# A change to a kernel

A Trainium2 kernel in raw Bass. Each change is traced through the code before it is run; then its result is given, and at the end why.

## The inputs

From the reference program:

~~~python
D_MODEL = 1024
BATCH = 1
SEQ = 1024
DEPTH = 1
D_MIX = D_MODEL
SB_HEADS = 8
HEAD_DIM = 64
SB_WIDTH = SB_HEADS * HEAD_DIM
CONV_GROUPS = 8
CONV_WIDTH = D_MIX - SB_WIDTH
CONV_K = 3
SB_BLOCK = 128
N_KEYS = 128
N_EXPERTS = N_KEYS * N_KEYS
PEER_HEADS = 8
PEER_DK = 256
D_HALF = PEER_DK // 2
PEER_TOPK = 16
PEER_CHUNK = 128
EPS = 1e-6
kernel_name = "hymba_sb_conv_peer_block"
_drawn_inputs = setup_inputs
def setup_inputs(seed: int = 0) -> dict:
    key = jax.random.key(seed)
    ks = jax.random.split(key, 14)
    f32 = jnp.float32
    nrm = lambda k, shape, s: jax.random.normal(k, shape, f32) * s
    gain = lambda k, shape: 1.0 + 0.02 * jax.random.normal(k, shape, f32)
    return {
        "x": jax.random.normal(ks[0], (BATCH, SEQ, D_MODEL), f32),
        "mix_norm_g": gain(ks[1], (DEPTH, D_MODEL)),
        "w_in": nrm(ks[2], (DEPTH, D_MODEL, 3 * SB_WIDTH + 3 * CONV_WIDTH), D_MODEL ** -0.5),
        "conv_w": nrm(ks[3], (DEPTH, CONV_K, CONV_WIDTH), 0.5),
        "conv_b": nrm(ks[4], (DEPTH, CONV_WIDTH), 0.02),
        "attn_out_g": gain(ks[5], (DEPTH, SB_WIDTH)),
        "conv_out_g": gain(ks[6], (DEPTH, CONV_WIDTH)),
        "w_out": nrm(ks[7], (DEPTH, D_MIX, D_MODEL), D_MIX ** -0.5),
        "ffn_norm_g": gain(ks[8], (DEPTH, D_MODEL)),
        "peer_wq": nrm(ks[9], (DEPTH, D_MODEL, PEER_HEADS * PEER_DK), D_MODEL ** -0.5),
        "peer_keys": nrm(ks[10], (DEPTH, 2, PEER_HEADS, N_KEYS, D_HALF), D_HALF ** -0.5),
        "peer_u": nrm(ks[11], (DEPTH, N_EXPERTS, D_MODEL), D_MODEL ** -0.5),
        "peer_v": nrm(ks[12], (DEPTH, N_EXPERTS, D_MODEL), 0.5),
        "final_norm_g": gain(ks[13], (D_MODEL,)),
    }
def setup_inputs(seed=0):
    import zlib
    import numpy as np
    out = dict(_drawn_inputs(seed))
    spreads = {}
    factors = {}
    for name, (base, spread) in spreads.items():
        noise = np.random.default_rng([zlib.crc32(name.encode()), seed]).standard_normal(out[name].shape)
        drawn = base * np.exp(spread * noise) if base else spread * noise
        out[name] = __import__('jax').numpy.asarray(drawn.astype(out[name].dtype))
    for name, factor in factors.items():
        out[name] = (out[name] * factor).astype(out[name].dtype)
    return out
~~~

## The kernel

This version passes the check below. Parts that the changes do not touch are left out, as marked.

~~~python
from contextlib import ExitStack
import concourse.bass as bass
from concourse import mybir
F32 = mybir.dt.float32
BF16 = mybir.dt.bfloat16
U32 = mybir.dt.uint32
ALU = mybir.AluOpType
ACT = mybir.ActivationFunctionType
AX_X = mybir.AxisListType.X
P = 128
EPS = 1e-6
EXP_SET, GELU_SET = "natural_log_exp_and_others", "gelu_apprx_tanh_and_others"
LOWEST = -3.0e38
MASKED = -1.0e30
D = 1024
KD = D // P
S = 1024
CHUNKS = S // P
BATCHES = [[0], [1, 2], [3, 4, 5], [6, 7]]
TMAX = max(len(b) for b in BATCHES) * P
HEADS, DH = 8, 64
W = HEADS * DH
JW = W // P
PH, TOPK, NKEYS = 8, 16, 128
LISTS = 2 * PH
SLOTS = PH * TOPK
EARLY_PARTS = 1
PARTS = 3
BODIES = SLOTS // 8
RING = 8
FOURS = 2
PE_COLS = 512
BANKS = 6
WSLOTS = 8
KEYS_STAY = 2
KEEP = 4
FULL_ROWS = 8
def group_of(c):
    return 4 if c < FOURS else 2
def lap_of(c):
    return RING // group_of(c)
def groups_of(c):
    return SLOTS // group_of(c)
def groups_ahead(c):
    return sum(groups_of(k) for k in range(c))
def proj_tiles():
    return [(kind, j) for j in range(JW) for kind in ("k", "q", "v", "hc", "gc", "gb")]
def att_blocks(c):
    return [(c, half, b) for half in range(2) for b in range(c, -1, -1)]
def heads_per_search(bi):
    return 2 if bi == 0 else 4
def search(at, k, c, h):
    at(k, "dve", "pair_sums", c, h)
    at(k, "dve", "top_pairs", c, h, 0)
    if heads_per_search(batch_of(c)) == 4:
        at(k + 1, "dve", "top_pairs", c, h, 2)
    at(k + 2, "dve", "gate_start", c, h)
    at(k + 2, "act", "gate_exp", c, h)
    for half in range(2):
        at(k + 2, "act", "spread", c, h, half)
    at(k + 3, "dve", "look_up", c, h)
    at(k + 4, "dve", "experts", c, h)
def front_steps(bi):
    chunks = BATCHES[bi]
    steps = {}
    def at(k, eng, *phase):
        steps.setdefault(k, []).append((eng, *phase))
    k = 0
    for c in chunks:
        at(k, "sp", "load_x", c)
        at(k, "act", "norm_x", c)
        at(k + 1, "pe", "turn_h", c)
        at(k + 2, "act", "store_h", c)
        k += 2
    k += 1
    for i, (kind, j) in enumerate(proj_tiles()):
        at(k, "pe", "proj", bi, i)
        if kind == "gc":
            at(k + 2, "dve", "gate_h", bi, j)
            at(k + 3, "act", "conv_tap2", bi, j)
        elif kind == "gb":
            at(k + 3, "dve", "conv_taps", bi, j)
        else:
            at(k + 2, "act", "store_proj", bi, i)
        k += 1
    k += 3
    if bi > 0:
        at(k, "sp", "load_x_again", chunks[0])
    done = k
    for c in chunks:
        for m in att_blocks(c):
            at(k, "pe", "att_z", m)
            at(k + 1, "act", "att_log", m)
            at(k + 2, "dve", "att_soft", m)
            at(k + 3, "pe", "att_suffix", m)
            if m[2] > 0:
                at(k + 4, "dve", "att_carry", m)
            at(k + 4, "act", "att_exp", m)
            at(k + 5, "pe", "att_out", m)
            k += 1
        d = max(k + 5, done)
        if c > chunks[0]:
            at(d, "sp", "load_x_again", c)
        at(d, "act", "square_mix", c)
        at(d + 1, "dve", "gain_mix", c)
        at(d + 1, "pe", "sum_mix", c)
        at(d + 1, "act", "root_mix", c)
        at(d + 2, "pe", "out_proj", c, 0)
        at(d + 3, "dve", "add_mix", c, 0)
        at(d + 3, "pe", "out_proj", c, 1)
        at(d + 4, "dve", "add_mix", c, 1)
        at(d + 5, "act", "square_x2", c)
        if bi > 0:
            d += 2
        at(d + 6, "dve", "norm_x2", c)
        at(d + 6, "sp", "spill", c)
        at(d + 7, "pe", "turn_xn", c)
        at(d + 8, "act", "store_xn", c)
        done = d + 9
        k = max(k, d - 5)
    k = max(k, done)
    if bi >= KEYS_STAY:
        at(k, "sp", "load_keys", bi)
    hs = heads_per_search(bi)
    for t in range(LISTS):
        at(k, "pe", "query", bi, t)
        at(k + 2, "act", "store_query", bi, t)
        at(k + 3, "pe", "key_scores", bi, t)
        at(k + 4, "dve", "top_keys", bi, t)
        k += 1
        if bi == 0 and (t + 1) % (2 * hs) == 0:
            search(at, k + 4, chunks[0], t // 2 + 1 - hs)
    if bi > 0:
        k += 4
        for c in chunks:
            for h in range(0, PH, hs):
                search(at, k, c, h)
                k += 4
    return [steps[i] for i in sorted(steps)]
COST = {"gate_h": 0.9, "conv_taps": 1.6, "att_soft": 0.8, "att_carry": 0.6, "gain_mix": 1.2, "add_mix": 1.3,
        "norm_x2": 1.2, "top_keys": 3.5, "pair_sums": 1.2, "top_pairs": 3.5, "gate_start": 0.8, "look_up": 3.8, "spread": 1.0,
        "experts": 0.8, "proj": 2.6, "att_z": 0.5, "att_suffix": 1.0, "att_out": 0.5, "out_proj": 3.5,
        "query": 2.6, "key_scores": 0.4, "turn_h": 1.0, "turn_xn": 1.0, "att_log": 1.8, "att_exp": 0.5,
        "norm_x": 3.0, "store_h": 3.0, "square_x2": 4.0, "store_xn": 2.0, "square_mix": 3.5, "root_mix": 1.5}
LONG_STEP = 2.0
BY_TOKENS = ("proj", "query", "key_scores", "top_keys", "gate_h", "conv_taps")
def timeline():
    out = []
    def phases(step):
        return [("front", *ph) for ph in step]
    def weight(bi, step):
        time = {"dve": 0.0, "pe": 0.0, "act": 0.0, "sp": 0.0}
        for eng, name, *_ in step:
            scale = len(BATCHES[bi]) * P / TMAX if name in BY_TOKENS else 1.0
            time[eng] += COST.get(name, 0.3) * scale
        return 0.15 + max(time["dve"] / 2.3, time["pe"] / 2.9, time["act"] / 3.5)
    early, known, chunk0 = 0, 0, [(g, part) for g in range(groups_of(0)) for part in range(PARTS)]
    def dve_time(step):
        return sum(COST.get(name, 0.0) for eng, name, *_ in step if eng == "dve")
    for step in front_steps(0):
        out += phases(step)
        if known:
            for _ in range(EARLY_PARTS):
                if chunk0[early][0] < known:
                    out.append(("group", 0, *chunk0[early]))
                    early += 1
        for eng, name, *args in step:
            if name == "experts":
                if not known:
                    out.append(("front", "sp", "load_chunk", 0))
                known = (args[1] + heads_per_search(0)) * TOPK // group_of(0)
    steps = {bi: front_steps(bi) for bi in range(1, len(BATCHES))}
    total = {bi: sum(weight(bi, s) for s in st) for bi, st in steps.items()}
    span = {bi: (BATCHES[bi - 1][0], BATCHES[bi][0]) for bi in steps}
    spent = dict.fromkeys(steps, 0.0)
    nxt = dict.fromkeys(steps, 0)
    for c in range(CHUNKS):
        busy = next((bi for bi, (a, b) in span.items() if a <= c < b), None)
        if busy is None:
            out.append(("body", c, 0, 1))
            if c > 0:
                out += [("front", "sp", "load_final_gain", c - 1), ("front", "act", "final_root", c - 1),
                        ("front", "dve", "final_scale", c - 1), ("front", "sp", "store_y", c - 1)]
            if c + 1 < CHUNKS:
                out.append(("front", "sp", "load_chunk", c + 1))
            out.append(("body", c, 1, BODIES - 2))
            out.append(("body", c, BODIES - 1, 1))
        else:
            a, b = span[busy]
            ahead = early * group_of(0) if a == 0 else 0
            for g in range(groups_of(c)):
                for part in range(PARTS):
                    done = (c - a) * SLOTS * PARTS + (g * PARTS + part + 1) * group_of(c) - ahead
                    if done <= 0:
                        continue
                    out.append(("group", c, g, part))
                    goal = total[busy] * (done + 0.01) / ((b - a) * SLOTS * PARTS - ahead)
                    while nxt[busy] < len(steps[busy]) and spent[busy] < goal:
# ... lines 199 to 202 left out
                        nxt[busy] += 1
                if g == (groups_of(c) // 4 if c + 1 < b else groups_of(c) * 7 // 8):
                    out.append(("front", "sp", "load_chunk", c + 1))
                if g == 0 and c > 0:
# ... lines 207 to 218 left out
def wide_groups(line):
    start = {}
    for b in range(1, len(BATCHES)):
        c = BATCHES[b][0] - 1
        found = line.index(("front", "dve", "pair_sums", BATCHES[b][0], 0))
        start[c] = min(g for g in range(groups_of(c)) if ("group", c, g, 0) in line[found:])
    return start
def narrow_groups(line):
    found = set()
    for b in range(1, len(BATCHES)):
        first = line.index(("front", "pe", "proj", b, 0))
        last = line.index(("front", "pe", "out_proj", BATCHES[b][-1], 1))
        if len(BATCHES[b]) <= len(BATCHES[b - 1]):
            continue
        found |= {ph[1:3] for ph in line[first:last] if ph[0] == "group" and ph[3] == 0}
    return found
EXP_STEPS = ("norm_x", "att_log", "att_exp", "root_mix", "square_x2", "gate_exp", "final_root")
def batch_of(c):
    return next(i for i, b in enumerate(BATCHES) if c in b)
def bank_uses(name, args):
    if name in ("turn_h", "turn_xn"):
        return [(name, args[0], i) for i in range(2)]
    if name in ("proj", "query", "key_scores"):
        return [(name, *args)]
    if name == "att_z":
        return [("att", args[0])]
    if name == "sum_mix":
        return [("sum", args[0])]
    if name == "out_proj":
        return [("out", *args, part) for part in range(2)]
    return []
# ... lines 250 to 271 left out
def build(nc, x, w_in, w_out, wq, keys, uv, cols_in, g_ffn, g_fin, out):
# ... lines 273 to 276 left out
    use_no, bank_no, before, freed_by, free_count = {}, {}, {}, {}, {"act": 0, "dve": 0}
    turns, holder = {"all": 0, "att": 0, "mix": 0}, {}
    for eng, name, *args in phases:
        for u in bank_uses(name, args):
            use_no[u] = len(use_no)
            pool_of = "att" if u[0] == "att" else "mix" if u[0] in ("sum", "out", "turn_xn") else "all"
            choice = {"all": range(BANKS), "att": range(2, BANKS), "mix": range(2)}[pool_of]
            bank_no[u] = choice[turns[pool_of] % len(choice)]
# ... lines 285 to 291 left out
    n_tiles = per_batch * len(BATCHES)
    loads = [(name, *args) for _, name, *args in phases if name in ("load_x", "load_x_again")]
    x_loads = {what: i + 1 for i, what in enumerate(loads)}
    searches = [(args[0], args[1]) for _, name, *args in phases if name == "experts"]
    search_no = {what: i + 1 for i, what in enumerate(searches)}
    def found(c, h):
        hs = heads_per_search(batch_of(c))
        return search_no[(c, h // hs * hs)]
    wt_proj = lambda bi, i: bi * per_batch + i
# ... lines 301 to 305 left out
    with ExitStack() as ctx:
        def sb(name, shape, dt=F32):
            return ctx.enter_context(nc.sbuf_tensor(name, shape, dt))
        def sem(name):
            return ctx.enter_context(nc.semaphore(name))
# ... lines 311 to 347 left out
        g_w = sb("g_w", [P, RING])
        gs = sb("gs", [P, 3, PH])
        hflat = hT[:, :, :].rearrange("p k t -> p (k t)")
        oflat = ocT[:, :, :].rearrange("p k t -> p (k t)")
        xbflat = xb[:, :, :].rearrange("p a d -> p (a d)")
        keys_home = vN[:, CHUNKS // 2:, :].rearrange("p c n -> p (c n)")
        key_dst = keys_home.rearrange("p (t n) -> p t n", t=LISTS)
        hcs = lb[:, 0, :]
        cu = rs[:, 0:TMAX + 2]
        ct = ab[:, 0, :]
        qt_tile = lambda t: qT[:, t % 2, :]
        def tk(c, half, what, h=None):
            lc = BATCHES[batch_of(c)].index(c)
            o = lc * 4 * SLOTS + (2 * half + what) * SLOTS
            v = oflat[:, o:o + SLOTS]
            if h is not None:
                v = v[:, h * TOPK:(h + 1) * TOPK]
            return v
        NPAIR = FULL_ROWS * TOPK + TOPK - FULL_ROWS
        REGION = 4 * TOPK * TOPK
        left_pairs = lb[:, :, :].rearrange("p a t -> p (a t)")
        n4 = 4 * TOPK
        best, pos = srch[:, 0:n4], srch[:, n4:2 * n4].bitcast(U32)
        pos_ab = srch[:, 2 * n4:4 * n4].bitcast(U32)
        pos_f = srch[:, 4 * n4:5 * n4].bitcast(BF16)
        idx_f = srch[:, 5 * n4:6 * n4].bitcast(BF16)
        num = srch[:, 6 * n4:8 * n4]
        gdif, gexp = srch[:, 8 * n4:9 * n4], srch[:, 9 * n4:10 * n4]
        def big(c):
            if c == 0:
                return xn[:, 1, :], acc[:, 1, :]
            return hflat[:, 0:REGION], hflat[:, REGION:2 * REGION]
        vacc = ctx.enter_context(nc.psum_tensor("vacc", [P, PE_COLS], F32))
        banks = [ctx.enter_context(nc.psum_tensor(f"bank{i}", [P, 512], F32)) for i in range(BANKS)]
        o_ps = ctx.enter_context(nc.psum_tensor("o_ps", [P, 512], F32))
        bank = lambda u: banks[bank_no[u]]
        x2_d = nc.dram_tensor("x2_scratch", (CHUNKS, P, D), F32).ap()
        xn_d = nc.dram_tensor("xn_scratch", (CHUNKS, P, D), F32).ap()
        s_const = sem("s_const")
        s_keyload = sem("s_keyload")
        s_keysin = sem("s_keysin")
        s_pool0 = sem("s_pool0")
        s_pool = sem("s_pool")
        s_tail0 = sem("s_tail0")
        s_x = sem("s_x")
        s_ss = sem("s_ss")
        s_hn = sem("s_hn")
        s_w = [sem(f"s_w{i}") for i in range(WSLOTS)]
        s_full = sem("s_full")
        s_act_free = sem("s_act_free")
        s_dve_free = sem("s_dve_free")
        s_u = sem("s_u")
        s_tap2 = sem("s_tap2")
        s_cv = sem("s_cv")
# ... lines 402 to 418 left out
        s_spread = sem("s_spread")
        s_exp = sem("s_exp")
        s_chunk = [sem(f"s_chunk{i}") for i in range(2)]
        s_idx = sem("s_idx")
# ... lines 423 to 436 left out
        N_SMALL = 8
        def lc_of(c):
            return BATCHES[batch_of(c)].index(c)
        def span(c):
            return slice(lc_of(c) * P, (lc_of(c) + 1) * P)
        def is_wide(c, i, q):
            return c in wide_from and lap_of(c) * i + q >= wide_from[c]
        def pe_slots(c, i, q):
            is_narrow = isinstance(i, int) and (c, lap_of(c) * i + q) in narrow
            return group_of(c) // 2 if is_narrow else group_of(c)
        def group_no(c, i, q):
            return i * lap_of(c) + (groups_ahead(c) + q)
        def slot_no(c, i, q):
            return i * RING + (c * SLOTS + q * group_of(c))
        def diags_ahead(c, i, q):
            g = lap_of(c) * i + q if isinstance(i, int) else SLOTS
            return slot_no(c, i, q) - sum(group_of(e[0]) // 2 for e in narrow if e < (c, g))
        def gather_line(eng_group, eng_front, me):
            for kind, *rest in line:
# ... lines 456 to 460 left out
                elif kind == "group":
                    c, g, part = rest
                    eng_group(c, g // lap_of(c), g % lap_of(c), part, g == 0, g == groups_of(c) - 1)
                else:
                    c, first, count = rest
                    if count == 1:
                        for q in range(lap_of(c)):
                            for part in range(PARTS):
                                eng_group(c, first, q, part, first == 0 and q == 0,
                                          first == BODIES - 1 and q == lap_of(c) - 1)
                    else:
                        yield c, first, count
        @block.sync
        def _(sp):
            sp.dma_start(cols[:, :], cols_in).then_inc(s_const, 16)
            state = {"x": 0, "w": 0}
            def last_use(n):
                bi, i = divmod(n, per_batch)
                if i < len(proj_tiles()):
                    return ("proj", bi, i)
                if i < len(proj_tiles()) + KD:
                    return ("out", BATCHES[bi][-1], 1, 1)
                return ("query", bi, i - len(proj_tiles()) - KD)
            def load_w():
# ... lines 485 to 492 left out
                elif i < len(proj_tiles()) + KD:
                    k = i - len(proj_tiles())
                    src = w_out[0, k * P:(k + 1) * P, :]
                else:
                    t = i - len(proj_tiles()) - KD
                    src = wq[t]
                sp.dma_start(wpool[:, n % WSLOTS, :], src).then_inc(s_w[n % WSLOTS], 16)
            def front(name, args):
                if name == "load_x":
                    c, = args
                    first_of_batch = c == BATCHES[batch_of(c)][0]
                    if c > 0:
                        sp.wait_ge(s_hn, c)
                    if first_of_batch and c > 0:
                        sp.wait_ge(s_full, use_no[("key_scores", batch_of(c) - 1, LISTS - 1)] + 1)
                    sp.dma_start(xb[:, 0, :], x[0, c * P:(c + 1) * P, :]).then_inc(s_x, 16)
                elif name == "load_x_again":
                    c, = args
                    if c > BATCHES[batch_of(c)][0]:
                        sp.wait_ge(s_spx, 32 * c)
                    else:
                        sp.wait_ge(s_hn, BATCHES[batch_of(c)][-1] + 1)
                    sp.dma_start(xb[:, 0, :], x[0, c * P:(c + 1) * P, :]).then_inc(s_x, 16)
                elif name == "spill":
                    c, = args
                    sp.wait_ge(s_xn2, c + 1)
                    sp.dma_start(x2_d[c], xb[:, 0, :]).then_inc(s_spx, 16)
                    sp.dma_start(xn_d[c], xb[:, 1, :]).then_inc(s_spx, 16)
                elif name == "load_keys":
                    bi, = args
                    c = BATCHES[bi][-1]
                    sp.wait_ge(s_spx, 32 * (c + 1))
                    sp.wait_ge(s_full, use_no[("turn_xn", c, 1)] + 1)
                    sp.dma_start(xbflat, keys).then_inc(s_keysin, 16)
                elif name == "load_chunk":
                    c, = args
                    if c >= 2:
                        sp.wait_ge(s_y, c - 1)
                        sp.wait_ge(s_out, 16 * (c - 1))
                    if c == 1:
                        sp.wait_ge(s_exp, found(0, PH - 1))
                    sp.wait_ge(s_spx, 32 * (c + 1))
                    sp.dma_start(xn[:, c % 2, :], xn_d[c]).then_inc(s_chunk[c % 2], 16)
                    sp.dma_start(acc[:, c % 2, :], x2_d[c]).then_inc(s_chunk[c % 2], 16)
                elif name == "load_final_gain":
                    c, = args
                    sp.wait_ge(s_fsq, c + 1)
                    sp.dma_start(xn[:, c % 2, :], bcast_rows(g_fin)).then_inc(s_fg, 16)
                elif name == "store_y":
                    c, = args
                    sp.wait_ge(s_y, c + 1)
                    sp.dma_start(out[0, c * P:(c + 1) * P, :], acc[:, c % 2, :]).then_inc(s_out, 16)
            def bcast_rows(g):
                return g.rearrange("o d -> (o d)").partition_broadcast(P)
            used = 0
            for kind, *rest in line:
                if kind != "front":
                    continue
                eng, name, *args = rest
                if eng == "sp":
                    if name == "load_x" and args[0] == 0:
                        front(name, args)
                        while state["w"] < WSLOTS:
                            load_w()
                        sp.dma_start(ffn_gain[:, :], bcast_rows(g_ffn)).then_inc(s_fgain, 16)
                        sp.dma_start(keys_home, keys).then_inc(s_keyload, 16)
                    else:
                        front(name, args)
                if eng == "pe":
                    if name in ("proj", "query"):
                        used += 1
                    if name == "out_proj" and args[1] == 1 and args[0] == BATCHES[batch_of(args[0])][-1]:
                        used += KD
                    while state["w"] < min(n_tiles, used + WSLOTS):
# ... lines 567 to 569 left out
        def _(pool):
# ... lines 571 to 587 left out
            def group(c, i, q, part, first, last):
                if part:
                    return
                n = i + c * BODIES
                h = (lap_of(c) * i + q) * group_of(c) // TOPK if isinstance(i, int) else PH - 1
                pool.wait_ge(s_exp, found(c, h))
                used = slot_no(c, i, q) - RING
                very_first = c == 0 and isinstance(i, int) and i == 0
                if not very_first:
                    pool.wait_ge(s_vd, used + 1)
                sl = slice(q * group_of(c), (q + 1) * group_of(c))
                nc.gpsimd.tensor_copy(cur_idx[:, sl], idx[:, c % KEEP, bass.ds(i * RING + q * group_of(c), group_of(c))])\
                    .then_inc(s_idx, 1)
                pool.wait_ge(s_idx, group_no(c, i, q) + 1)
                pool.sem_inc(s_go, 1)
                for s in range(q * group_of(c), (q + 1) * group_of(c)):
                    if not very_first:
                        pool.wait_ge(s_vd, used + s % group_of(c) + 1)
                        pool.wait_ge(s_vp, used + s % group_of(c) + 1)
                        pool.sem_inc(s_go, 1)
                    nc.gpsimd.indirect_dma_start(ring[:, s, :], None, uv,
# ... lines 609 to 616 left out
        def _(act):
            chain = {"ss": 0, "l": 0}
            tables = {"now": ""}
            def use_tables(name):
                if tables["now"] != name:
                    nc.scalar.preload_act_table_set(name)
                    tables["now"] = name
            def ss(ins):
                chain["ss"] += 1
                ins.then_inc(s_ss, 1)
                act.wait_ge(s_ss, chain["ss"])
            def inv_root(dst, src, n, done):
                ss(nc.scalar.activation(dst, src, ACT.Ln, bias=eps[:, 0:1], scale=1.0 / n))
                nc.scalar.activation(dst, dst, ACT.Exp, scale=-0.5).then_inc(done, 1)
            def group(c, i, q, part, first, last):
                if part == 0:
                    return
                n = i + c * BODIES
                sl = slice(q * group_of(c), (q + 1) * group_of(c))
                if part == 1:
                    use_tables(GELU_SET)
                    act.wait_ge(s_dot, group_no(c, i, q) + 1)
                    nc.scalar.activation(g_ge[:, sl], dots[:, sl], ACT.Gelu_apprx_tanh).then_inc(s_gge, 1)
                    return
                act.wait_ge(s_gw, group_no(c, i, q) + 1)
                for s in range(pe_slots(c, i, q)):
                    nc.scalar.activation(diag[:, q * group_of(c) + s, :], ident[:, :], ACT.Copy,
                                         scale=g_w[:, q * group_of(c) + s:q * group_of(c) + s + 1]).then_inc(s_diag, 1)
            def front(name, args):
                if name in EXP_STEPS:
                    use_tables(EXP_SET)
                if name == "norm_x":
                    c, = args
                    bi = batch_of(c)
                    if c == 0:
                        act.wait_ge(s_pool, 8)
                        act.wait_ge(s_const, 16)
                    act.wait_ge(s_x, 16 * x_loads[("load_x", c)])
                    if c - 1 in BATCHES[bi]:
                        act.wait_ge(s_full, use_no[("turn_h", c - 1, 1)] + 1)
                    ss(nc.scalar.activation(xb[:, 1, :], xb[:, 0, :], ACT.Square, accum_out=st[:, 0:1]))
                    ss(nc.scalar.activation(st[:, 1:2], st[:, 0:1], ACT.Ln, bias=eps[:, 0:1], scale=1.0 / D))
                    ss(nc.scalar.activation(st[:, 2:3], st[:, 1:2], ACT.Exp, scale=-0.5))
                    nc.scalar.activation(xb[:, 1, :], xb[:, 0, :], ACT.Copy, scale=st[:, 2:3]).then_inc(s_hn, 1)
                elif name == "store_h":
                    c, = args
                    if c > 0:
                        act.wait_ge(s_exp, found(BATCHES[batch_of(c)][0] - 1, PH - 1))
                    for k in range(KD):
                        u = ("turn_h", c, k // 4)
                        if k % 4 == 0:
                            act.wait_ge(s_full, use_no[u] + 1)
                        ins = nc.scalar.activation(hT[:, k, span(c)], bank(u)[:, (k % 4) * P:(k % 4 + 1) * P],
                                                   ACT.Copy, scale=gm[:, k:k + 1])
                        if k % 4 == 3:
                            ins.then_inc(s_act_free, 1)
                elif name == "store_proj":
                    bi, t = args
                    kind, j = proj_tiles()[t]
                    chunks = BATCHES[bi]
                    T = len(chunks) * P
                    u = ("proj", bi, t)
                    act.wait_ge(s_full, use_no[u] + 1)
                    src = bank(u)[:, 0:T]
                    if kind == "k":
                        ins = nc.scalar.activation(kT[:, j, chunks[0] * P:chunks[0] * P + T], src, ACT.Copy)
                    elif kind == "q":
                        ins = nc.scalar.activation(qT[:, j, 0:T], src, ACT.Copy, scale=DH ** -0.5)
                    elif kind == "v":
                        ins = nc.scalar.activation(vN[:, chunks[0]:chunks[0] + len(chunks), j * P:(j + 1) * P],
                                                   src.rearrange("p (c n) -> p c n", n=P), ACT.Copy)
                    else:
                        if bi + j > 0:
                            act.wait_ge(s_u, bi * JW + j)
                        ins = nc.scalar.activation(hcs[:, 0:T], src, ACT.Copy)
                    ins.then_inc(s_act_free, 1)
                elif name == "conv_tap2":
                    bi, j = args
                    T = len(BATCHES[bi]) * P
# ... lines 696 to 720 left out
                elif name == "square_mix":
                    c, = args
                    act.wait_ge(s_o, att_no[(c, 1, 0)] + 1)
                    act.wait_ge(s_dve_free, freed_by[("proj", batch_of(c), len(proj_tiles()) - 1)][1])
                    if c > BATCHES[batch_of(c)][0]:
                        act.wait_ge(s_full, use_no[("turn_xn", c - 1, 1)] + 1)
                        act.wait_ge(s_spx, 32 * c)
# ... lines 728 to 753 left out
                elif name == "store_query":
                    bi, t = args
                    T = len(BATCHES[bi]) * P
# ... lines 757 to 761 left out
                elif name == "gate_exp":
                    c, h0 = args
                    n = heads_per_search(batch_of(c)) * TOPK
                    act.wait_ge(s_gd, search_no[(c, h0)])
                    nc.scalar.activation(gexp[:, 0:n], gdif[:, 0:n], ACT.Exp).then_inc(s_ge, 1)
                elif name == "spread":
                    c, h0, half = args
                    n = heads_per_search(batch_of(c)) * TOPK
                    if half == 0:
                        act.wait_ge(s_pos, search_no[(c, h0)])
# ... lines 772 to 789 left out
        def _(pe):
            def take(u):
                if before[u]:
                    freed(before[u])
                return bank(u)
            def w_tile(n):
                pe.wait_ge(s_w[n % WSLOTS], 16 * (n // WSLOTS + 1))
                return wpool[:, n % WSLOTS, :]
            def freed(u):
                eng, count = freed_by[u]
                pe.wait_ge(s_act_free if eng == "act" else s_dve_free, count)
            def group(c, i, q, part, first, last):
                if part != 2:
# ... lines 803 to 808 left out
                if first_wide:
                    pe.wait_ge(s_gain, BATCHES[batch_of(c) + 1][-1] + 1)
                for s in range(pe_slots(c, i, q)):
                    pe.wait_ge(s_diag, diags_ahead(c, i, q) + s + 1)
                    ins = nc.tensor.matmul(vacc[:, :], diag[:, q * group_of(c) + s, :], ring[:, q * group_of(c) + s, D:D + PE_COLS],
                                           start=first and s == 0, stop=last and s == group_of(c) - 1,
                                           skip_group_check=True)
                    if wide:
                        ins = nc.tensor.matmul(o_ps[:, :], diag[:, q * group_of(c) + s, :], ring[:, q * group_of(c) + s, D + PE_COLS:2 * D],
                                               start=first_wide and s == 0, stop=last and s == group_of(c) - 1,
                                               skip_group_check=True)
                    ins.then_inc(s_vp, 1 if s + 1 < pe_slots(c, i, q) else group_of(c) - s)
            def front(name, args):
                if name in ("turn_h", "turn_xn"):
                    c, = args
                    if name == "turn_h":
                        pe.wait_ge(s_hn, c + 1)
                    else:
                        pe.wait_ge(s_xn2, c + 1)
                    for i in range(2):
# ... lines 829 to 833 left out
                elif name == "proj":
                    bi, t = args
                    kind, j = proj_tiles()[t]
                    chunks = BATCHES[bi]
                    T = len(chunks) * P
                    if t == 0:
                        freed(("turn_h", chunks[-1], 1))
                    b = take(("proj", bi, t))
                    w = w_tile(wt_proj(bi, t))
                    if kind == "v":
                        for lc in range(len(chunks)):
                            for k in range(KD):
                                ins = nc.tensor.matmul(b[:, lc * P:(lc + 1) * P], hT[:, k, lc * P:(lc + 1) * P],
                                                       w[:, k * P:(k + 1) * P], start=k == 0, stop=k == KD - 1)
                    else:
                        for k in range(KD):
                            ins = nc.tensor.matmul(b[:, 0:T], w[:, k * P:(k + 1) * P], hT[:, k, 0:T],
# ... lines 851 to 880 left out
                elif name == "att_out":
# ... lines 882 to 884 left out
                    if c > 0 and kb == c and half == 0:
                        pe.wait_ge(s_sq, c)
                        pe.wait_ge(s_gain, c)
                        if c == BATCHES[batch_of(c)][0]:
                            summed = [w for w in wide_from if w < BATCHES[batch_of(c) - 1][0]]
                            if summed:
                                pe.wait_ge(s_fsum, max(summed) + 1)
# ... lines 892 to 908 left out
                elif name == "out_proj":
                    c, n = args
                    pe.wait_ge(s_gain, c + 1)
                    for part in range(2):
                        b = take(("out", c, n, part))
                        src = (qT, ocT)[part]
                        for j in range(JW):
                            w = w_tile(wt_out(batch_of(c), part * JW + j))
                            ins = nc.tensor.matmul(b[:, :], src[:, j, span(c)], w[:, n * 512:(n + 1) * 512],
                                                   start=j == 0, stop=j == JW - 1)
                        ins.then_inc(s_full, 1)
                elif name == "query":
                    bi, t = args
                    T = len(BATCHES[bi]) * P
# ... lines 923 to 930 left out
                elif name == "key_scores":
                    bi, t = args
                    if t == 0 and bi < KEYS_STAY:
                        pe.wait_ge(s_keyload, 16)
                    elif t == 0:
                        pe.wait_ge(s_keysin, 16 * (bi - KEYS_STAY + 1))
                    keysT = key_dst if bi < KEYS_STAY else xbflat.rearrange("p (t n) -> p t n", t=LISTS)
                    freed(("query", bi, t))
                    b = take(("key_scores", bi, t))
# ... lines 940 to 950 left out
        def _(dve):
            n_tk = [0]
            n_mx = [0]
            def count(ins):
                n_tk[0] += 1
                ins.then_inc(s_tk, 1)
            def passed():
                dve.wait_ge(s_tk, n_tk[0])
            def tkc(ins):
                count(ins)
                passed()
            def group(c, i, q, part, first, last):
                n = i + c * BODIES
                G = group_no(c, i, q)
                sl = slice(q * group_of(c), (q + 1) * group_of(c))
                if part == 2:
                    weights(c, i, q, G, sl)
                    if is_wide(c, i, q):
                        dve.sem_inc(s_vd, group_of(c))
                    else:
                        add_rows(c, i, q, G, first, pe_slots(c, i, q))
                    return
                if first and part == 0:
                    dve.wait_ge(s_chunk[c % 2], 32 * (c // 2 + 1))
                half = q * group_of(c) + part * group_of(c) // 2
                for s in range(half, half + group_of(c) // 2):
                    dve.wait_ge(s_gat[s], (n + 1) * 16)
                    ins = nc.vector.tensor_tensor_reduce(out=ring[:, s, 0:D], in0=ring[:, s, 0:D],
# ... lines 979 to 983 left out
            def weights(c, i, q, G, sl):
                dve.wait_ge(s_gge, G + 1)
                nc.vector.tensor_tensor(g_w[:, sl], g_ge[:, sl],
                                        gate[:, c % KEEP, bass.ds(i * RING + q * group_of(c), group_of(c))], ALU.mult)\
                    .then_inc(s_gw, 1)
            def add_rows(c, i, q, G, first, by_pe):
                dve.wait_ge(s_gw, G + 1)
                for k in range(group_of(c)):
                    if not (first and c == 0 and k == 0):
                        dve.wait_ge(s_vd, slot_no(c, i, q) + k)
                    s = q * group_of(c) + k
                    lo = PE_COLS if k < by_pe else 0
                    nc.vector.scalar_tensor_tensor(out=acc[:, c % 2, lo:D], in0=ring[:, s, D + lo:2 * D],
                                                   scalar=g_w[:, s:s + 1], in1=acc[:, c % 2, lo:D],
                                                   op0=ALU.mult, op1=ALU.add).then_inc(s_vd, 1)
            def front(name, args):
                if name == "gate_h":
                    bi, j = args
                    T = len(BATCHES[bi]) * P
# ... lines 1003 to 1006 left out
                    if bi + j > 0:
                        dve.wait_ge(s_cv, 2 * (bi * JW + j))
                        before = (bi, j - 1) if j else (bi - 1, JW - 1)
                        gb = ("proj", before[0], proj_tiles().index(("gb", before[1])))
                        dve.wait_ge(s_dve_free, freed_by[gb][1])
# ... lines 1012 to 1018 left out
                elif name == "conv_taps":
                    bi, j = args
                    T = len(BATCHES[bi]) * P
# ... lines 1022 to 1052 left out
                elif name == "att_carry":
                    m, = args
                    c, half, kb = m
                    n = att_no[m]
                    dve.wait_ge(s_soft, n + 1)
                    dve.wait_ge(s_sfx, n + 1)
                    if kb == c:
                        ins = nc.vector.tensor_copy(rs[:, 0:512], lb[:, n % 2, :])
                    else:
                        dve.wait_ge(s_carry, carry_no[(c, half, kb + 1)])
                        ins = nc.vector.tensor_tensor(rs[:, 0:512], rs[:, 0:512], lb[:, n % 2, :], ALU.add)
                    ins.then_inc(s_carry, 1)
                elif name == "gain_mix":
                    c, = args
                    dve.wait_ge(s_sq, c + 1)
                    for part, (src, dst) in enumerate(((o_ps[:, :].rearrange("p (j t) -> p j t", j=JW),
                                                        qT[:, :, span(c)]),
                                                       (ocT[:, :, span(c)], ocT[:, :, span(c)]))):
                        gv = ga[:, part, :].rearrange("p (j o) -> p j o", o=1).broadcast_to([P, JW, P])
                        ins = nc.vector.tensor_tensor(dst, src, gv, ALU.mult)
                    ins.then_inc(s_gain, 1)
                elif name == "add_mix":
                    c, n = args
                    cols = slice(n * 512, (n + 1) * 512)
                    if n == 0:
                        dve.wait_ge(s_act_free, freed_by[("sum", c)][1])
                        if c > 0:
                            dve.wait_ge(s_x, 16 * x_loads[("load_x_again", c)])
                    for part in range(2):
                        u = ("out", c, n, part)
                        dve.wait_ge(s_full, use_no[u] + 1)
                        if part:
                            dve.wait_ge(s_dve_free, freed_by[("out", c, n, 0)][1])
                        ins = nc.vector.scalar_tensor_tensor(out=xb[:, 0, cols], in0=bank(u)[:, :],
                                                             scalar=st[:, 6 + part:7 + part], in1=xb[:, 0, cols],
                                                             op0=ALU.mult, op1=ALU.add)
                        ins.then_inc(s_dve_free, 1)
                elif name == "norm_x2":
                    c, = args
                    dve.wait_ge(s_r2, c + 1)
                    if c == 0:
                        dve.wait_ge(s_fgain, 16)
                    nc.vector.scalar_tensor_tensor(out=xb[:, 1, :], in0=xb[:, 0, :], scalar=st[:, 10:11],
                                                   in1=ffn_gain[:, :], op0=ALU.mult, op1=ALU.mult).then_inc(s_xn2, 1)
                elif name == "top_keys":
                    bi, t = args
                    u = ("key_scores", bi, t)
                    h, half = t // 2, t % 2
                    dve.wait_ge(s_full, use_no[u] + 1)
                    lists = []
                    for lc, c in enumerate(BATCHES[bi]):
# ... lines 1104 to 1121 left out
                elif name == "pair_sums":
                    c, h0 = args
                    bi = batch_of(c)
                    hs = heads_per_search(bi)
                    dve.wait_ge(s_dve_free, freed_by[("key_scores", bi, 2 * (h0 + hs) - 1)][1])
                    if search_no[(c, h0)] > 1:
                        dve.wait_ge(s_exp, search_no[(c, h0)] - 1)
                    n = hs * TOPK
                    v1, v2 = (tk(c, i, 0)[:, h0 * TOPK:h0 * TOPK + n] for i in range(2))
# ... lines 1131 to 1163 left out
                elif name == "gate_start":
                    c, h0 = args
                    hs = heads_per_search(batch_of(c))
                    n = hs * TOPK
                    bv = best[:, 0:n].rearrange("p (h k) -> p h k", h=hs)
# ... lines 1169 to 1182 left out
                elif name == "look_up":
                    c, h0 = args
                    hs = heads_per_search(batch_of(c))
                    n = 2 * hs * TOPK
                    onehot, picked = (r.bitcast(BF16)[:, 0:n * TOPK] for r in big(c))
# ... lines 1188 to 1205 left out
                elif name == "experts":
                    c, h0 = args
                    hs = heads_per_search(batch_of(c))
                    n = hs * TOPK
                    to = slice(h0 * TOPK, h0 * TOPK + n)
# ... lines 1211 to 1219 left out
                    nc.vector.tensor_tensor(gate[:, c % KEEP, to].rearrange("p (h k) -> p h k", h=hs), ev,
                                            gs[:, 2, 0:hs].rearrange("p (h o) -> p h o", o=1)
                                            .broadcast_to([P, hs, TOPK]), ALU.mult).then_inc(s_exp, 1)
                elif name == "final_sum":
                    c, = args
# ... lines 1225 to 1243 left out
_ARGS = ["x", "w_in", "w_out", "peer_wq", "peer_keys", "uv", "cols", "ffn_norm_g", "final_norm_g"]
def kernel(**inputs):
# ... lines 1246 to 1258 left out
    arrays, args = {}, []
    for name in _ARGS:
        a = _np.ascontiguousarray(data[name])
        arrays[f"in_{name}"] = a
        args.append(nc.dram_tensor(f"in_{name}", a.shape, mybir.dt.from_np(a.dtype), kind="ExternalInput").ap())
    out = nc.dram_tensor("out", (1, S, D), F32, kind="ExternalOutput").ap()
# ... lines 1265 to 1268 left out
~~~

## The check

Each version is built for the chip and then run in the instruction-level simulator with its race detector on. The run must end, and the outputs must be finite and agree with the reference within bounds. A version can fail by a data race, a semaphore race, a deadlock, NaN or inf, wrong values, a read of memory that it has not written, or a refusal by the build. The simulator fills memory that was never written with NaN and refuses most reads of bytes that still belong to an earlier tile.

## Change 1, to the kernel above

~~~diff
--- before.py
+++ after.py
@@ -16,7 +16,7 @@
 KD = D // P
 S = 1024
 CHUNKS = S // P
-BATCHES = [[0], [1, 2], [3, 4, 5], [6, 7]]
+BATCHES = [[0, 1], [2, 3, 4], [5, 6, 7]]
 TMAX = max(len(b) for b in BATCHES) * P
 HEADS, DH = 8, 64
 W = HEADS * DH
@@ -32,7 +32,7 @@
 PE_COLS = 512
 BANKS = 6
 WSLOTS = 8
-KEYS_STAY = 2
+KEYS_STAY = 1
 KEEP = 4
 FULL_ROWS = 8
 def group_of(c):
@@ -84,7 +84,7 @@
             at(k + 2, "act", "store_proj", bi, i)
         k += 1
     k += 3
-    if bi > 0:
+    if len(chunks) > 1:
         at(k, "sp", "load_x_again", chunks[0])
     done = k
     for c in chunks:
@@ -130,9 +130,9 @@
         k += 1
         if bi == 0 and (t + 1) % (2 * hs) == 0:
             search(at, k + 4, chunks[0], t // 2 + 1 - hs)
-    if bi > 0:
-        k += 4
-        for c in chunks:
+    k += 8 if bi == 0 else 4
+    if len(chunks) > 1:
+        for c in chunks[1 if bi == 0 else 0:]:
             for h in range(0, PH, hs):
                 search(at, k, c, h)
                 k += 4
@@ -168,7 +168,8 @@
             if name == "experts":
                 if not known:
                     out.append(("front", "sp", "load_chunk", 0))
-                known = (args[1] + heads_per_search(0)) * TOPK // group_of(0)
+                if args[0] == 0:
+                    known = (args[1] + heads_per_search(0)) * TOPK // group_of(0)
     steps = {bi: front_steps(bi) for bi in range(1, len(BATCHES))}
     total = {bi: sum(weight(bi, s) for s in st) for bi, st in steps.items()}
     span = {bi: (BATCHES[bi - 1][0], BATCHES[bi][0]) for bi in steps}
@@ -374,7 +375,7 @@
         num = srch[:, 6 * n4:8 * n4]
         gdif, gexp = srch[:, 8 * n4:9 * n4], srch[:, 9 * n4:10 * n4]
         def big(c):
-            if c == 0:
+            if batch_of(c) == 0:
                 return xn[:, 1, :], acc[:, 1, :]
             return hflat[:, 0:REGION], hflat[:, REGION:2 * REGION]
         vacc = ctx.enter_context(nc.psum_tensor("vacc", [P, PE_COLS], F32))
@@ -530,7 +531,7 @@
                         sp.wait_ge(s_y, c - 1)
                         sp.wait_ge(s_out, 16 * (c - 1))
                     if c == 1:
-                        sp.wait_ge(s_exp, found(0, PH - 1))
+                        sp.wait_ge(s_exp, found(BATCHES[0][-1], PH - 1))
                     sp.wait_ge(s_spx, 32 * (c + 1))
                     sp.dma_start(xn[:, c % 2, :], xn_d[c]).then_inc(s_chunk[c % 2], 16)
                     sp.dma_start(acc[:, c % 2, :], x2_d[c]).then_inc(s_chunk[c % 2], 16)
@@ -660,7 +661,7 @@
                     nc.scalar.activation(xb[:, 1, :], xb[:, 0, :], ACT.Copy, scale=st[:, 2:3]).then_inc(s_hn, 1)
                 elif name == "store_h":
                     c, = args
-                    if c > 0:
+                    if batch_of(c) > 0:
                         act.wait_ge(s_exp, found(BATCHES[batch_of(c)][0] - 1, PH - 1))
                     for k in range(KD):
                         u = ("turn_h", c, k // 4)
@@ -1076,7 +1077,7 @@
                     cols = slice(n * 512, (n + 1) * 512)
                     if n == 0:
                         dve.wait_ge(s_act_free, freed_by[("sum", c)][1])
-                        if c > 0:
+                        if ("load_x_again", c) in x_loads:
                             dve.wait_ge(s_x, 16 * x_loads[("load_x_again", c)])
                     for part in range(2):
                         u = ("out", c, n, part)
~~~

### Trace

1. Hunks in order.
 - `BATCHES` becomes `[[0, 1], [2, 3, 4], [5, 6, 7]]`; `TMAX` stays 384. Touches every `span`, `tk`, `vN`, `kT` index and the timeline.
 - `KEYS_STAY = 1`: batch 1 now loads keys into `xbflat`.
 - `load_x_again` for the first chunk of any batch longer than one: `xb[:, 0]`, `s_x`.
 - Searches for the rest of batch 0 start at `k += 8`.
 - `known` counts chunk 0 only.
 - `big(c)` uses `xn[:, 1]`, `acc[:, 1]` for both chunks of batch 0.
 - `load_chunk(1)` waits for `found(1, 7)`.
 - `store_h` skips its `s_exp` wait for batch 0.
 - `add_mix` waits for the reload when one exists.

2. Keys. `keys_home` is `vN[:, 4:, :]`. Batch 0 stores v into `vN[:, 0:2]`, so the keys survive. Batch 1 stores v into `vN[:, 2:5]`, destroying part of them. Is a batch 0 `key_scores` still reading? The store waits on `s_full` of a batch 1 `proj`, later on PE than every batch 0 `key_scores`; the Trainium skill on TensorE says matmuls start and complete in program order. Batch 1 reads `xbflat` after `s_keysin` 16*(1-1+1) = 16, batch 2 after 32. `load_keys(1)` waits `s_spx` 160 and `turn_xn(4, 1)`, so chunk 4's spill has been read out. `load_x(5)` waits for `key_scores(1, 15)`.

3. Batch 0 reloads. Loads are x0, x1, again 0, again 1, so `s_x` is 16, 32, 48, 64. `load_x(1)` waits `s_hn` 1, `norm_x(1)` waits 32 and `turn_h(0, 1)`. `load_x_again(0)` waits `s_hn` 2, after both normalisations have read `xb[:, 0]`. `add_mix(0)` waits 48. `load_x_again(1)` waits `s_spx` 32 and `add_mix(1)` waits 64. Without the changed `add_mix` line chunk 0 would use chunk 1's rows; it is there.

4. PE order in batch 0, where `d += 2` does not apply. Chunk 0 has two attention blocks, so d = k+5 and chunk 1's first `att_out` falls in step d, ahead of `sum_mix(0)` in d+1. It waits `s_gain` 1. `gain_mix(0)` waits only for `square_mix(0)`, which ACT reaches in step d and which waits for `att_out` of (0,1,0) in step d-1. DVE's work before `gain_mix(0)` includes an `att_carry` whose suffix is on PE in step d-1, earlier than the waiting `att_out`. No cycle forms.

5. Search order. Let k0 be the first query step. Chunk 0 searches sit at k0+8, 12, 16, 20, the last `experts` at k0+24. Chunk 1 starts at k0+16+8 = k0+24; the earlier `experts` was inserted first, so numbers run 1..4 then 5..8. `pair_sums(1, 0)` waits `s_exp` 4. All `top_keys` end at k0+19. The `tk` offset for lc 1 is 512, for lc 2 1024, within 4*384 = 1536 columns.

6. Scratch. With hs = 2, `look_up` takes 64*16 = 1024 bf16 elements, 512 float columns of a 1024-column row. `load_chunk(1)` writes the same `xn[:, 1]` and `acc[:, 1]` after `s_exp` 8, the end of chunk 1's last search. Chunk 0's early groups use parity 0. Later batches use `hflat`; `store_h(2)` waits `found(1, 7)`, and `store_h(5)` waits `found(4, 7)`. ACT's later writes to `hcs` in `lb` follow that same wait.

7. Early groups. `known` first becomes 8 at k0+12. Steps k0+13 to k0+20 give 8 parts; with hs = 2 the step after each later `pair_sums` is empty, so 22–24, 26–28, 30–32, 34–36, 38–40 give 15. `early` is 23, below the 96 entries, and g = 7 is below `known`. Restricting `known` to chunk 0 keeps chunk 1 searches from resetting it to 8.

8. Does `load_x(2)` overwrite `xb[:, 0]` while chunk 1's spill still reads it? Group 7 part 2 gives done = 24*4-92 = 4, so batch 1's first step may be emitted before `load_chunk(1)` at g = 8. The left-out lines 199–202 hold the exact emission. The printed waits are `s_hn` 2 and `key_scores(0, 15)`; `load_chunk(0)` waits only 32. The Trainium skill on DMA says two DMAs of one queue are not ordered. The same hole is seen at the passing code's `load_x(3)`, whose printed SP waits reach 64, not 96, but that does not itself close it. ACT's square, root and store lines 728–753 and PE lines 829–833 are left out, so a transitive `s_spx` wait cannot be ruled in or out. It stays open and counts as a risk, not a found fault.

9. `KEEP` = 4. Chunk 4 takes slot 0 in the last search of batch 1, well into chunk 1; chunk 0's groups are earlier on DVE. DVE waited `s_gat` for them, each gather following the Pool copy of `idx`. Chunks 5, 6, 7 take slots 1, 2, 3; by the costs the searches fall at roughly the last third of span (2, 5), so chunk 7's is inside chunk 4, after chunk 3.

10. Wide groups start in chunks 1 and 4. `pair_sums(2, 0)` comes before chunk 1's end, and `pair_sums(5, 0)` before chunk 4's end, so neither `min` is empty. The first wide matmul of chunk 1 waits `s_gain` 5, after batch 1's last use of `o_ps`. The first `att_out` of chunk 5 takes w < 2, hence `s_fsum` 2, chunk 1's sum. `narrow_groups` skips batch 2, since 3 <= 3.

11. Chunk loads. `load_chunk(2)` falls at 7/8 of chunk 1: it needs `s_y` 1, `s_out` 16, `s_spx` 96, all earlier in line. `load_chunk(3)` at a quarter of chunk 2 needs `s_y` 2 and `s_spx` 128; `load_chunk(5)` at 7/8 of chunk 4 needs 192. Chunks 5 to 7 now run as bodies; 5 is not in `wide_from`, so `is_wide` short-circuits with a register index, and `pe_slots` tests `isinstance` first. Nothing hangs here.

12. Weighing. Buffers, counts and queue order close on printed lines. The only open place is step 8, a possible race resting on unseen lines. The riskiest new access otherwise is chunk 1's search in `xn[:, 1]` and `acc[:, 1]`, closed by `sp.wait_ge(s_exp, found(BATCHES[0][-1], PH - 1))`. The forecast is a pass, with a data race as the alternative.

Verdict before the run: it passes the check (chance of passing: 66 in 100).

### Result

The version passed the check.

## Why change 1 passed

A near version deadlocked:

~~~text
DeadlockException: Deadlock detected!
simulate(): machine quiescent with 65 timeline(s) still parked — deadlock:
  core 0 I-10358: parked on SemWait { wait: SyncWait { sync_type: semaphore, id: 158, ant_name: Some("s_diag"), wait_mode: sem_ge_imm, wait_value: Some(9), wait_reg: None }, receive_overhead_ns: 29 }
  core 0 I-14939: parked on SemWait { wait: SyncWait { sync_type: semaphore, id: 141, ant_name: Some("s_exp"), wait_mode: sem_ge_imm, wait_value: Some(4), wait_reg: None }, receive_overhead_ns: 7 }
[cut]
~~~

From that version to this one:

~~~diff
--- before.py
+++ after.py
@@ -131,5 +131,5 @@
         if bi == 0 and (t + 1) % (2 * hs) == 0:
             search(at, k + 4, chunks[0], t // 2 + 1 - hs)
-    k += 4
+    k += 8 if bi == 0 else 4
     if len(chunks) > 1:
         for c in chunks[1 if bi == 0 else 0:]:
~~~

The easiest place to break is where chunk 1's first search follows chunk 0's last. The rule comes from the code: `pair_sums` runs `dve.wait_ge(s_exp, search_no[(c, h0)] - 1)`, and only `experts`, on the same DVE stream, raises `s_exp`.

With k0 the first query step, chunk 0's last search starts at k0+20 and its `experts` falls in k0+24. `k += 8 if bi == 0 else 4` starts chunk 1's first search at k0+24. The earlier `experts` was inserted into that step first, so it precedes `pair_sums(1, 0)`, and `s_exp` can reach 4.

With the near version's `k += 4`, both searches start at k0+20. `pair_sums(1, 0)`, search 5, then waits for `s_exp` 4 ahead of the `experts` that makes it 4. That matches I-14939, parked on `s_exp` 4.

I-10358 fits as a consequence. One early part per step from k0+13 to k0+19 gives seven parts: groups 0 and 1 whole, plus part 0 of group 2. Eight diagonals exist, so PE waits for `s_diag` 9. The message does not name the engines; the code does.

The trace in hindsight. Step 5 decided it, with the right steps and search numbers.

Step 4 is false in "an `att_carry` whose suffix is on PE in step d-1": the only chunk 1 carry ahead of `gain_mix(0)` is for (1, 0, 1), with suffix in d-2 and carry in d-1. The order still closes.

Step 3 is false in "chunk 0 would use chunk 1's rows": the reload would still be issued, merely without DVE's wait, so the rows read would be unordered (not run).

Step 9 is inexact in "the last search of batch 1": with four heads to a search, chunk 4 has the last two searches of that batch, and both write slot 0.

Step 8's doubt is settled for this simulator run only: the race detector did not object, but the unseen lines leave the chip's ordering unshown. Steps 9 and 10 placed later searches by estimated costs, and step 8's emission rested on left-out timeline lines.

To carry over. When a change adds searches that share scratch and wait for the previous one's last phase on the same engine, lay out the step numbers at the seam and check that the incrementing phase is emitted before the waiting one.
